# A change to a kernel

A Trainium2 kernel in raw Bass. Each change is traced through the code before it is run; then its result is given, and at the end why.

## The inputs

From the reference program:

~~~python
D_MODEL = 1024
BATCH = 1
SEQ = 256
DEPTH = 1
HEAD_DIM = 64
ATTN_HEADS = 8
ATTN_WIDTH = ATTN_HEADS * HEAD_DIM
ROPE_DIM = HEAD_DIM // 4
ROPE_THETA = 500000.0
DILATED_PATTERNS = ((128, 1), (512, 4), (2048, 16))
HG_HEADS = 4
HG_EXPAND = 128
HG_VDIM = 128
HG_KDIM = HG_HEADS * HG_EXPAND
HG_WIDTH = HG_HEADS * HG_VDIM
HG_CHUNK = 64
MIX_WIDTH = ATTN_WIDTH + HG_WIDTH
IN_SIZES = (ATTN_WIDTH, ATTN_WIDTH, ATTN_WIDTH, HG_KDIM, HG_KDIM, HG_WIDTH, HG_WIDTH)
IN_COLS = sum(IN_SIZES)
D_FF = 2816
EPS = 1e-6
NEG_INF = -1e30
DEPTH_2 = 2
CHUNK = 64
D_A = D_MODEL // 2
S5_H = 16
S5_G = D_A // S5_H
S5_P = 64
DT_MIN = 1e-3
DT_MAX = 1e-1
D_B = D_MODEL - D_A
POOL_WINDOWS = (2, 4, 8, 16)
POOL_GROUPS = len(POOL_WINDOWS)
POOL_C = D_B // POOL_GROUPS
SB_HEADS = 16
SB_HEAD_DIM = D_MODEL // SB_HEADS
SB_BLOCK = 128
N_EXPERTS = 16
N_EXPERT_GROUPS = 4
EXPERTS_PER_GROUP = N_EXPERTS // N_EXPERT_GROUPS
TOP_K = 2
D_EXPERT = 512
PLE_DIM = 256
LN_EPS = 1e-5
F32 = jnp.float32
def setup_inputs(seed=0):
    out = dict(first_inputs(seed))
    for name, value in second_inputs(seed + 1).items():
        if name != "x":
            out[name + "_2"] = value
    return out
def setup_inputs(seed=0):
    import zlib
    import numpy as np
    out = dict(_drawn_inputs(seed))
    spreads = {}
    factors = {'q_norm': 3.985,
     'k_norm': 4.227,
     's5_lambda_re_2': 64.0,
     's5_b_re_2': 3.438,
     'ffn2_norm': 3.438,
     's5_b_im_2': 6.584,
     's5_c_re_2': 2.778,
     's5_c_im_2': 3.234,
     'ln_ffn_g_2': 2.814,
     'ln_ffn_b_2': 2.954}
    for name, (base, spread) in spreads.items():
        noise = np.random.default_rng([zlib.crc32(name.encode()), seed]).standard_normal(out[name].shape)
        drawn = base * np.exp(spread * noise) if base else spread * noise
        out[name] = jnp.asarray(drawn.astype(out[name].dtype))
    for name, factor in factors.items():
        out[name] = (out[name] * factor).astype(out[name].dtype)
    return out
~~~

## The kernel

This version passes the check below. Parts that the changes do not touch are left out, as marked.

~~~python
from contextlib import ExitStack
import math
import numpy as np
import concourse.bass as bass
from concourse import mybir
from concourse.alu_op_type import AluOpType as ALU
F32 = mybir.dt.float32
I32 = mybir.dt.int32
F32R = mybir.dt.float32r
ACT = mybir.ActivationFunctionType
AX = mybir.AxisListType.X
T = 256
D = 1024
ALPHA = 4 ** 0.25
CAP = 64
# ... lines 16 to 21 stand in the diff
PARAMS = [("n1", 8), ("nm", 8), ("n2", 8), ("lb", 8), ("hgn", 1), ("qn", 64), ("kn", 64), ("lre", 16),
          ("lim", 16), ("ldt", 16), ("sd", 4), ("ps", 4), ("rb", 16), ("rw", 128), ("bre", 512), ("bim", 512)]
CONSTS = [("ident", 128), ("ones", 128), ("tri", 128), ("strict", 128), ("neg", 128), ("abias", 384),
          ("hgm", 128), ("seg", 256), ("cos", 16), ("sin", 16), ("invc", 64), ("lower", 16), ("iota", 64)]
def offsets(table):
    at, out = 0, {}
    for name, n in table:
        out[name] = (at, n)
        at += n
    return out, at
class Op:
    def __init__(self, eng, fn, after):
        self.eng, self.fn, self.after = eng, fn, after
# ... lines 35 to 38 left out
        self.flag, self.limit, self.ready = flag, limit, ready
# ... lines 40 to 42 left out
class Queues:
# ... lines 44 to 47 left out
    def put(self, eng, fn, *after):
        flat = []
        def add(x):
            if isinstance(x, (list, tuple)):
                for y in x:
                    add(y)
            elif x is not None:
                x.wanted = True
                flat.append(x)
        add(after)
        op = Op(eng, fn, flat)
        (self.main if eng == "sp" else self.q)[eng].append(op)
# ... lines 60 to 63 left out
    def split(self, flag, limit, ready):
        r = Arms(flag, limit, ready)
        ready.wanted = True
# ... lines 67 to 82 left out
    def number(self, sems):
        for eng, ops in self.main.items():
            n = 0
            def count(ops, n):
                for op in ops:
                    if op.sem is None and op.wanted:
                        n += 1
                        op.sem, op.value = sems[eng], n
                return n
            for op in ops:
                if isinstance(op, Arms):
                    each = [count(arm[eng], n) for arm in op.arms]
                    n = max(each)
                    op.pads[eng] = [(sems[eng], m, n - m) for m in each]
                    op.ends[eng].sem, op.ends[eng].value = sems[eng], n
                else:
                    n = count([op], n)
    def emit(self, eng, handle):
# ... lines 101 to 109 left out
        def run(ops, seen):
            for op in ops:
                if isinstance(op, Arms):
                    wait([op.ready], seen)
                    v = handle.value_load(op.flag, min_val=0, max_val=T)
                    with handle.If(v < op.limit):
                        arm(op, 0, dict(seen))
                    with handle.Else():
                        arm(op, 1, dict(seen))
# ... lines 119 to 123 left out
        def arm(op, which, seen):
            run(op.arms[which][eng], seen)
            sem, at, pad = op.pads[eng][which]
            if pad:
                handle.wait_ge(sem, at)
                handle.sem_inc(sem, pad)
        run(self.main[eng], {})
def build(nc, a):
    Q = Queues()
    ctx = ExitStack()
    with ctx:
        base = -(-nc.sbuf_base // 64) * 64
        mem = [0]
        def place(name, at, cols, dt=F32):
            return nc.alloc_sbuf_tensor_at(name, [128, cols], dt, offset=base + 4 * at)[:, :]
        def sb(name, cols, dt=F32):
            at = mem[0]
            mem[0] += -(-cols // 16) * 16
            return place(name, at, cols, dt)
# ... lines 143 to 145 left out
        whi, wlo = sb("whi", SPLIT * SCOLS, F32R), sb("wlo", SPLIT * SCOLS, F32R)
# ... lines 147 to 160 left out
        FB = 9728
        CS, CM = place("CS", rest, 8192), place("CM", rest + 8192, 1536)
        HS, HF = place("HS", rest + FB, 1024), place("HF", rest + FB + 1024, 1024)
        HTh, HTl = place("HTh", rest + FB + 2048, 1024, F32R), place("HTl", rest + FB + 3072, 1024, F32R)
        TMP = place("TMP", rest + FB + 4096, 2048)
        n_phase = [0]
        def phase(start=0):
            n_phase[0] += 1
            at, tag = [start], f"p{n_phase[0]}_"
            def carve(cols, dt=F32):
                at[0] += cols
                assert at[0] <= rest_cols, (at, rest_cols)
                return place(f"{tag}{at[0]}", rest + at[0] - cols, cols, dt)
            carve.at = at
            return carve
        banks = [ctx.enter_context(nc.psum_tensor(f"pb{i}", [128, 512], F32)) for i in range(8)]
        sems = {e: sem("e_" + e) for e in Q.ENGINES}
        raw_sem = [sem(f"raw{i}") for i in range(RAW)]
        hi_sem = [sem(f"hi{i}") for i in range(SPLIT)]
        lo_sem = [sem(f"lo{i}") for i in range(SPLIT)]
        used_sem = [sem(f"used{i}") for i in range(SPLIT)]
# ... lines 182 to 192 left out
        def small(n):
            at = small_at[0]
            small_at[0] += n
            assert small_at[0] <= 768
            return SM[:, at:at + n]
        def pe(fn, *after):
            return Q.put("pe", fn, *after)
        def act(fn, *after):
            return Q.put("act", fn, *after)
        def dve(fn, *after):
            return Q.put("dve", fn, *after)
        def pool(fn, *after):
            return Q.put("pool", fn, *after)
        n_misc = [0]
        def load(dst, src, *after, eng="act"):
            n_misc[0] += 1
            return Q.fixed(Q.put(eng, lambda e: e.dma_start(dst, src), *after), sem(f"d_m{n_misc[0]}"), 16, 16)
# ... lines 210 to 222 stand in the diff
        def queue_loads():
            for n, src in enumerate(plan):
                dst = raw[:, n % RAW * SCOLS:n % RAW * SCOLS + src.shape[-1]]
                free = Op("dve", None, [])
                if n >= RAW:
                    m = n - RAW
                    Q.fixed(free, lo_sem[m % SPLIT], m // SPLIT + 1)
                op = Q.put("sp", lambda e, dst=dst, src=src: e.dma_start(dst, src), free if n >= RAW else None)
                Q.fixed(op, raw_sem[n % RAW], 16 * (n // RAW + 1), 16)
                loaded.append(op)
        loaded = []
        def split_block():
            n = state["split"]
            state["split"] += 1
            cols, s, r = plan[n].shape[-1], n % SPLIT * SCOLS, n % RAW * SCOLS
# ... lines 238 to 249 stand in the diff
            def __init__(self, src):
                self.n = state["use"]
                state["use"] += 1
                assert plan[self.n].tensor.name == src.tensor.name and plan[self.n].offset == src.offset
                pump()
                assert self.n < state["split"]
                s, cols = self.n % SPLIT * SCOLS, src.shape[-1]
                self.ap = whi[:, s:s + cols], wlo[:, s:s + cols]
                self.here = split_done[self.n]
            def done(self, op):
                used[self.n] = Q.fixed(op, used_sem[self.n % SPLIT], self.n // SPLIT + 1)
# ... lines 261 to 263 left out
        bank_read = [[] for _ in range(8)]
        turn = [0]
        def bank(first=0):
            turn[0] += 1
            b = first + turn[0] % (8 - first)
            w = bank_read[b]
            bank_read[b] = []
            return b, w
# ... lines 272 to 277 left out
        def both(x, f):
            return [f(y) for y in x]
        def split2(dst, src, ready, free=None, scale=None):
            h, l = dst
            if scale is None:
                c = act(lambda e: e.copy(h, src), ready, free)
                return dve(lambda e: e.tensor_tensor(l, src, h.bitcast(F32), ALU.subtract), c)
            c = act(lambda e: e.activation(h, src, ACT.Copy, scale=scale), ready, free)
            return dve(lambda e: e.scalar_tensor_tensor(l, src, scale, h.bitcast(F32), ALU.mult, ALU.subtract), c)
# ... lines 287 to 289 left out
        rw_ready = split2((rwh, rwl), par("rw"), l_par)
        ident_split = act(lambda e: e.copy(identr, ident), l_con)
# ... lines 292 to 294 left out
        def transposes(src3, src_ready, weight, xt_read):
            out = []
            for kp in range(4):
                b, w = bank()
# ... lines 299 to 306 left out
                if weight is None:
                    r = split2([x[:, kp * 512:kp * 512 + 512] for x in (XTh, XTl)], P[:, :], t, xt_read)
                else:
                    for k in range(2):
                        i = 2 * kp + k
                        r = split2(both(XT3, lambda x: x[:, i, :]), P[:, k * 256:k * 256 + 256], [t, r] if k else t,
# ... lines 313 to 315 left out
                pump()
            return out
        def rms_transpose(x_ready, weight, xn_free, xt_read):
# ... lines 319 to 321 left out
                                                               ALU.mult, ALU.add, ss[:, t:t + 1]), x_ready, xn_free)
            s2 = dve(lambda e: e.tensor_scalar(rs, ss, 1.0 / D, 1e-6, ALU.mult, ALU.add), s1)
            s3 = act(lambda e: e.activation(rs, rs, ACT.Sqrt), s2)
            s4 = dve(lambda e: e.reciprocal(rs, rs), s3)
            for t in range(2):
# ... lines 327 to 337 stand in the diff
                W = blk.view(c=2)
                def go(e):
                    for c in range(2):
                        n = 2 * g + c
# ... lines 342 to 353 stand in the diff
                    n = 2 * g + c
                    blk = Block(w13[n])
                    b, w = bank(4)
                    P = banks[b]
                    def up(e, W=both(blk.ap, lambda x: x.rearrange("p (k c f) -> p k c f", k=8, c=2)), P=P):
                        for half in range(2):
                            for k in range(8):
                                i = mm3(e, P[:, half * 256:half * 256 + 256], both(W, lambda x: x[:, k, half, :]),
                                        both(XT3, lambda x: x[:, k, :]), k == 0, k == 7)
                        return i
                    u = pe(up, w, blk.here, xt_ready)
                    blk.done(u)
                    s = n % 4
                    hs, hf = HS[:, s * 256:s * 256 + 256], HF[:, s * 256:s * 256 + 256]
                    sl = act(lambda e, hs=hs, P=P: e.activation(hs, P[:, 0:256], ACT.Silu), u, hs_read[s])
                    if gates is not None:
                        gate, g_ready = gates(g // 2)
                        sl = pool(lambda e, hs=hs, gate=gate: e.tensor_tensor(hs, hs, gate, ALU.mult), sl, g_ready)
                    m = dve(lambda e, hs=hs, hf=hf, P=P: e.tensor_tensor(hf, hs, P[:, 256:512], ALU.mult),
# ... lines 373 to 384 stand in the diff
                x = X3[:, b // 2, (b % 2) * 512:(b % 2) * 512 + 512]
                if scale_x is None:
                    o = dve(lambda e, x=x, b=b: e.scalar_tensor_tensor(x, banks[b][:, :], scale_acc, x, ALU.mult,
                                                                       ALU.add), ready, x_ready)
                else:
# ... lines 390 to 394 left out
        def down_proj(src, lhs3, ready, first=0, kcount=8):
            free = [x for b in range(first, first + 4) for x in bank_read[b]]
            for g in range(kcount // 2):
                blk = Block(src[g])
                def go(e, g=g, W=blk.view(c=2)):
                    for c in range(2):
                        k = 2 * g + c
                        for t in range(2):
                            for h in range(2):
                                i = mm3(e, banks[first + 2 * t + h][:, :],
                                        both(lhs3, lambda x: x[:, k, t * 128:t * 128 + 128]),
                                        both(W, lambda x: x[:, c, h * 512:h * 512 + 512]), k == 0, k == kcount - 1)
# ... lines 407 to 409 left out
                pump()
            return d
        def proj_T(src, rhs3, ready, evac, kcount=8):
            for g in range(src.shape[0]):
                blk = Block(src[g])
                b, w = bank()
                P = banks[b]
                def go(e, W=blk.view(k=kcount), P=P):
                    for c in range(2):
                        for k in range(kcount):
                            i = mm3(e, P[:, c * 256:c * 256 + 256], both(W, lambda x: x[:, k, c * 128:c * 128 + 128]),
                                    both(rhs3, lambda x: x[:, k, :]), k == 0, k == kcount - 1)
# ... lines 422 to 425 left out
                pump()
            return d
        def proj_tok(src, ready, evac):
            b0, w0 = bank()
            b1, w1 = bank()
            ds = [None, None]
            for half in range(2):
                blk = Block(src[half])
                W = blk.view(k=4)
                for t, b in ((0, b0), (1, b1)):
                    def go(e, half=half, t=t, b=b, W=W):
                        for k in range(4):
                            i = mm3(e, banks[b][:, :], both(XT3, lambda x: x[:, 4 * half + k, t * 128:t * 128 + 128]),
                                    both(W, lambda x: x[:, k, :]), half == 0 and k == 0, half == 1 and k == 3)
                        return i
                    ds[t] = pe(go, blk.here, (w0, w1)[t] if half == 0 else None, ready)
                blk.done(ds[1])
                pump()
# ... lines 444 to 449 left out
        def tables(free):
# ... lines 451 to 498 left out
            while n < T:
# ... lines 500 to 534 left out
        plan_ffn(a["ffn1_w13"], a["ffn1_w2"], 11)
        plan_all(a["w_hf"], a["w_hq"], *(a["w_tok"][i] for i in range(5)), a["w_out"])
        plan_ffn(a["ffn2_w13"], a["ffn2_w2"], 11)
        plan_all(a["ab_in"])
        plan.append(a["pool_w"])
        plan.append(a["w_glu"])
        plan_all(a["ab_out"])
        for i in range(2):
            if i:
                plan_all(a["sb_q"], a["sb_k"], a["sb_v"][0], a["sb_v"][1], a["sb_out"])
# ... lines 545 to 551 stand in the diff
        d = ffn(a["ffn1_w13"], a["ffn1_w2"], 11, xt)
        x_ready = add_acc(None, 0.5, d)
        xt = rms_transpose(x_ready, par("nm"), xt, None)
        carve = phase()
        F, Gt, G, E1, E2 = (carve(1024) for _ in range(5))
        qk = [carve(1024), carve(1024)]
        V, HI, SHG = carve(1024), carve(1024), carve(1024)
        qkT = [carve(1024), carve(1024)]
        attS, ksT = G, F
        prev = carve(1536)
        NP = 3
        PB = [carve(384) for _ in range(NP)]
        PT = [carve(384) for _ in range(NP)]
# ... lines 565 to 570 left out
        proj_T(a["w_hf"], XT3, xt, evac_f)
# ... lines 572 to 657 left out
        for h in range(4):
            b, w = bank()
# ... lines 660 to 673 left out
            k = act(lambda e, h=h, P=P: e.copy(ksT[:, h * 256:h * 256 + 256], P[:, 256:512]), rd[-1])
# ... lines 675 to 677 left out
        for c in range(3):
            b, w = bank()
# ... lines 680 to 687 left out
            if c == 0:
                s = act(lambda e, P=P: e.copy(prev[:, 0:512], P[:, :]), t)
# ... lines 690 to 699 left out
        for tt in range(2):
            b, w = bank()
# ... lines 702 to 731 left out
        def rec_transposes():
            for hp in range(2):
                b, w = bank()
# ... lines 735 to 743 left out
                r = split2([x[:, (4 + 2 * hp) * 256:(6 + 2 * hp) * 256] for x in (XTh, XTl)], P[:, :], t, p_last,
# ... lines 745 to 749 left out
        for i in range(2):
            q3 = qk[i].rearrange("p (t d) -> p t d", t=2)
            for gp in range(2):
                b, w = bank()
# ... lines 754 to 762 left out
                r = act(lambda e, i=i, gp=gp, P=P: e.copy(qkT[i][:, gp * 512:gp * 512 + 512], P[:, :]), t)
# ... lines 764 to 770 left out
        def scores(h):
            r = slice((h % 2) * 64, (h % 2) * 64 + 64)
            hp = h // 2
            b, w = bank()
# ... lines 775 to 795 left out
        def turn_p(h, ready):
            p = PB[h % NP]
            b, w = bank()
# ... lines 799 to 805 left out
            r = act(lambda e: e.copy(PT[h % NP], P[:, 0:384]), t, pt_free[h % NP])
# ... lines 807 to 809 left out
        def pv(h, ready):
            if h % 2 == 0:
                pv_bank[0] = bank()
# ... lines 813 to 823 left out
            if h % 2:
                r = split2(both(XT3, lambda x: x[:, h // 2, :]), P[:, 0:256], t, p_last)
# ... lines 826 to 840 left out
        xt = rms_transpose(x_ready, par("n2"), None, None)
        d = ffn(a["ffn2_w13"], a["ffn2_w2"], 11, xt)
# ... lines 843 to 869 left out
        def state_space(xt):
            carve = phase(FB)
            uT, vT = XN[:, 0:1024], XN[:, 1024:2048]
            yh, yl = carve(1024, F32R), carve(1024, F32R)
            ygs = [x.rearrange("p (k t) -> p k t", k=4) for x in (yh, yl)]
            NB = 2
            at0 = carve.at[0]
            BU, PA, PBB, WW = ([carve(512) for _ in range(NB)] for _ in range(4))
# ... lines 878 to 884 left out
            def evac(g, P, d):
                dst = (uT, vT)[g // 2][:, (g % 2) * 512:(g % 2) * 512 + 512]
                got[g] = act(lambda e: e.copy(dst, P[:, :]), d)
                return [got[g]]
            p_last = proj_T(a["ab_in"], XT3, xt, evac)
# ... lines 890 to 905 left out
            lv = split2((yh, yl), vT, level)
# ... lines 907 to 909 left out
            for gp in range(2):
                b, w = bank()
                P = banks[b]
                def go(e, gp=gp, P=P):
                    for k in range(2):
                        g = 2 * gp + k
                        i = mm3(e, P[:, k * 256:k * 256 + 256], both(pw, lambda x: x[:, g, :]),
                                both(ygs, lambda x: x[:, g, :]), True, True)
                    return i
                t = pe(go, w, blk.here, lv)
                for k in range(2):
                    g = 2 * gp + k
                    r = split2(both(XT3, lambda x: x[:, 4 + g, :]), P[:, k * 256:k * 256 + 256], [t, r] if k else t,
# ... lines 923 to 926 left out
            pump()
# ... lines 928 to 930 left out
            free = [dict() for _ in range(NB)]
# ... lines 932 to 934 left out
            def first(j):
                q, r = j // 4, slice(32 * (j % 4), 32 * (j % 4) + 32)
                f = free[j % NB]
                b, w = bank()
# ... lines 939 to 946 left out
                cp = act(lambda e: e.copy(bu, P[:, :]), t, f.get("pe", bufs_free))
# ... lines 948 to 951 left out
                w1 = dve(lambda e: e.tensor_tensor(ww[:, 0:256], pA[:, 0:256], pA[:, 256:512], ALU.add), m1,
                         f.get("ww"))
                w2 = pool(lambda e: e.tensor_tensor(ww[:, 256:512], pB[:, 0:256], pB[:, 256:512], ALU.subtract),
# ... lines 955 to 957 left out
                z2 = dve(lambda e: e.tensor_tensor_scan(zz[:, 256:512], rj, ww[:, 256:512], 0.0, ALU.mult, ALU.add),
                         w2)
                f["ww"] = z2
                a1 = dve(lambda e: e.tensor_tensor(p1, zz, csj, ALU.mult), z2, w2)
# ... lines 962 to 965 left out
            def second(j, ready):
                q = j // 4
                if j % 4 == 0:
                    y_bank[0] = bank()
# ... lines 970 to 980 left out
                if j % 4 == 3:
# ... lines 982 to 985 left out
                    yg_done.append(split2(both(ygs, lambda x: x[:, q, :]), yg3[:, q, :], s))
            for j in range(17):
                if j < 16:
                    if y_bank[0] is not None and (turn[0] + 1) % 8 == y_bank[0][0]:
                        turn[0] += 1
# ... lines 991 to 998 left out
            cat_done = list(pool_done)
            for mp in range(2):
                b, w = bank()
                P = banks[b]
                def go(e, mp=mp, P=P):
                    for c in range(2):
                        m = 2 * mp + c
                        for k in range(4):
                            i = mm3(e, P[:, c * 256:c * 256 + 256], both(wg, lambda x: x[:, k, m * 128:m * 128 + 128]),
                                    both(ygs, lambda x: x[:, k, :]), k == 0, k == 3)
# ... lines 1009 to 1015 left out
                cat_done.append(split2([x[:, mp * 512:mp * 512 + 512] for x in (XTh, XTl)], dst, s))
            blk.done(t)
            pump()
            return down_proj(a["ab_out"], XT3, cat_done), cat_done
        def stick_breaking(xt):
            carve = phase()
            qT, kT, V = carve(2048), carve(2048), carve(2048)
            NB = 3
            ZS = [carve(384) for _ in range(NB)]
            EE = [carve(384) for _ in range(NB)]
            LL = [carve(384) for _ in range(NB)]
            WW = [carve(384) for _ in range(NB)]
# ... lines 1028 to 1039 left out
            proj_T(a["sb_q"], XT3, xt, evac_q)
            proj_T(a["sb_k"], XT3, xt, evac_k)
            for h in range(2):
                def evac_v(t, P, d, h=h):
                    r = act(lambda e: e.copy(V3[:, t, h * 512:h * 512 + 512], P[:, :]), d)
                    got["v"].append(r)
                    return [r]
                p_last = proj_tok(a["sb_v"][h], xt, evac_v)
# ... lines 1048 to 1053 left out
            def head_a(h):
                r, hp, i = slice((h % 2) * 64, (h % 2) * 64 + 64), h // 2, h % NB
                b, w = bank()
# ... lines 1057 to 1070 left out
            def head_b(h, ready):
                i = h % NB
                b, w = bank()
# ... lines 1074 to 1088 left out
            def head_c(h, ready):
                i, hv = h % NB, slice(h * 64, h * 64 + 64)
                if h % 2 == 0:
                    pvb[0] = bank()
# ... lines 1093 to 1101 left out
                if h % 2:
                    r = split2(both(XT3, lambda x: x[:, h // 2, :]), P[:, 0:256], t, p_last)
# ... lines 1104 to 1117 left out
        low = con("lower").rearrange("p (i j) -> p i j", i=4)
        def router(xt):
            carve = phase(2048)
            cmp1, cmp2 = carve(128), carve(128)
            b, w = bank()
            P = banks[b]
            rw2 = both((rwh, rwl), lambda x: x.rearrange("p (k e) -> p k e", k=8))
            def go(e):
                for t in range(2):
                    for k in range(8):
                        i = mm3(e, P[:, t * 16:t * 16 + 16], both(XT3, lambda x: x[:, k, t * 128:t * 128 + 128]),
                                both(rw2, lambda x: x[:, k, :]), k == 0, k == 7)
                return i
            t = pe(go, w, xt, rw_ready)
# ... lines 1132 to 1140 left out
            def ranks(v, groups, out, s):
                vj = v.unsqueeze(2).to_broadcast([128, groups, 4, 4])
                vi = v.unsqueeze(3).to_broadcast([128, groups, 4, 4])
                lw = low.unsqueeze(1).to_broadcast([128, groups, 4, 4])
                x, y = c1[:, 0:groups, :, :], c2[:, 0:groups, :, :]
# ... lines 1146 to 1163 left out
            b, w = bank()
# ... lines 1165 to 1167 left out
                    i = mm(e, P[:, 0:16], con("ones"), mask.rearrange("p (t e) -> p t e", t=2)[:, t, :], t == 0, t == 1)
                return i
            t = pe(go, w, gates_ready, l_con)
            s = dve(lambda e: e.tensor_reduce(wsum[:, 0:1], P[:, 0:16], AX, ALU.max), t, gates_ready)
            bank_read[b] = [s]
            return gates_ready, dve(lambda e: e.tensor_copy(flag, wsum[:, 0:1]), s)
# ... lines 1174 to 1179 stand in the diff
            def go(e):
                for t in range(2):
                    i = e.transpose(P[0:16, t * 128:t * 128 + 128], g3[:, t, :], ident)
                return i
            t = pe(go, w, gates_ready)
            gt_done = dve(lambda e: e.tensor_copy(gT[0:16, :], P[0:16, 0:256]), t, x_split[1], ple_done)
            bank_read[b] = [gt_done]
            ready = []
            for ep in range(8):
                b, w = bank(4)
# ... lines 1190 to 1192 left out
                        x = 2 * ep + k
                        i = mm(e, P[:, k * 256:k * 256 + 256], ident[0:16, x:x + 1].to_broadcast([16, 128]),
                               gT[0:16, :], True, True)
                    return i
                t = pe(go, w, gt_done)
                r = act(lambda e, ep=ep, P=P: e.copy(GG[:, 512 * ep:512 * ep + 512], P[:, :]), t, x_split[1],
# ... lines 1199 to 1205 stand in the diff
            carve(2048)
            Pm = carve(2048, F32R)
            SG = carve(4096, F32R)
            XG = [carve(2048, F32R) for _ in range(2)]
            PD = place(f"pairs{i}", rest + carve.at[0] - 2048, 4096, F32R)
            Y = carve(1024, F32R), carve(1024, F32R)
            S = [carve(512) for _ in range(2)]
            hs = [carve(128) for _ in range(2)]
            HP = [carve(256, F32R) for _ in range(2)]
            slot_gate = carve(16)
            mask2 = mask.rearrange("p (t e) -> p t e", t=2)
            b, w = bank(4)
# ... lines 1218 to 1228 left out
            oh = []
            for t in range(2):
                at = rank[:, 16 * t:16 * t + 16].unsqueeze(2).to_broadcast([128, 16, 64])
                oh.append(dve(lambda e, t=t, at=at: e.tensor_tensor(P4[:, t, :, :], iota, at, ALU.is_equal), s, ple_done))
            Pm3 = Pm.rearrange("p (t n) -> p t n", t=2)
            SG3 = SG.rearrange("p (x t) -> p x t", x=16)
            X2 = both(x_split[0], lambda x: x.rearrange("p (t d) -> p t d", t=2))
            XG5 = [x.rearrange("p (r k h n) -> p k r h n", r=2, k=8, h=2) for x in XG]
            xg_ready = {}
            PD3 = PD.rearrange("p (t x n) -> p t x n", t=2, x=16)
            PD5 = PD.rearrange("p (t x h n) -> p t x h n", t=2, x=16, h=2)
            pd = [eng(lambda e, t=t, copy=copy: copy(e)(PD5[:, t, :, :, :], P4[:, t, :, :].bitcast(F32).unsqueeze(2)
                                                        .to_broadcast([128, 16, 2, 64])), oh[t], ple_done)
                  for t, eng, copy in ((0, act, lambda e: e.copy), (1, dve, lambda e: e.tensor_copy))]
            def gather(e, P, p, ks):
                for n, k in enumerate(ks):
                    for t in range(2):
                        for x in range(2):
                            j = mm(e, P[:, n * 128:n * 128 + 128], X2[x][:, t, k * 128:k * 128 + 128],
                                   Pm3[:, t, p * 128:p * 128 + 128], t == 0 and x == 0, t == 1 and x == 1)
                return j
            def gathered(p, ks, P, ready):
                src = P.rearrange("p (k r n) -> p k r n", r=2, n=64)
                dst = [XG5[p % 2][:, ks[0]:ks[-1] + 1, :, x, :] for x in range(2)]
                c = act(lambda e: e.copy(dst[0], src), ready)
                return c, lambda *after: xg_ready.setdefault(p, []).append(dve(lambda e: e.tensor_tensor(
                    dst[1], src, dst[0].bitcast(F32), ALU.subtract), c, *after))
            for half in range(2):
                b, w = bank(4)
                ks = range(4 * half, 4 * half + 4)
                t = pe(lambda e, P=banks[b], ks=ks: gather(e, P, 0, ks), w, oh, x_split[1])
                gathered(0, ks, banks[b][:, :], t)[1]()
                bank_read[b] = [xg_ready[0][-1]]
            sg_ready = []
            for q in range(8):
                b, w = bank(4)
                def go(e, q=q, P=banks[b]):
                    for k in range(2):
                        for t in range(2):
                            j = mm(e, P[:, k * 256 + t * 128:k * 256 + t * 128 + 128], PD3[:, t, 2 * q + k, :], identr,
                                   True, True)
                    return j
                t = pe(go, w, pd, ident_split)
                dst = SG[:, q * 512:q * 512 + 512]
                if q % 2:
                    c = act(lambda e, dst=dst, P=banks[b]: e.copy(dst, P[:, :]), t, ple_done)
                else:
                    c = dve(lambda e, dst=dst, P=banks[b]: e.tensor_copy(dst, P[:, :]), t, ple_done)
                bank_read[b] = [c]
                sg_ready.append(c)
            b, w = bank(4)
            def go(e, P=banks[b]):
                for x in range(16):
                    for t in range(2):
                        j = mm(e, P[:, x * 16:x * 16 + 16], PD3[:, t, x, :].bitcast(F32), gat[:, 16 * t:16 * t + 16],
                               t == 0, t == 1)
                return j
            t = pe(go, w, pd)
            sg_ready.append(dve(lambda e, P=banks[b]: e.tensor_copy(slot_gate, P[:, 0:256:17]), t, ple_done))
            bank_read[b] = [sg_ready[-1]]
            acc_free = [x for b in range(4) for x in bank_read[b]]
            y_ready = [[x for b in (4, 5) for x in bank_read[b]]]
            h_ready, spread_at = {}, [None]
            def up(g, c, w):
                blk = Block(w13[2 * g + c])
                p, r = g // 4, g // 2 % 2
                P = banks[6 + g % 2]
                W = blk.view(k=8)
                def go(e):
                    for k in range(8):
                        rows = XG[p % 2][:, (8 * r + k) * 128:(8 * r + k) * 128 + 128]
                        mm(e, P[:, c * 256:c * 256 + 256], rows, W[0][:, k, :], k == 0, False)
                        j = mm(e, P[:, c * 256:c * 256 + 256], rows, W[1][:, k, :], False, k == 7)
                    return j
                u = pe(go, w, blk.here, xg_ready[p])
                blk.done(u)
                return u
            def fold(g, copied):
                P = banks[6 + g % 2]
                ks = range(2 * (g % 4), 2 * (g % 4) + 2)
                more = g < 28
                def go(e):
                    for v in range(2):
                        for c in range(2):
                            j = mm(e, P[:, (2 * v + c) * 64:(2 * v + c) * 64 + 64],
                                   S[g % 2][:, (2 * c + v) * 128:(2 * c + v) * 128 + 128], ident2, True, True)
                    return gather(e, P[:, 256:512], g // 4 + 1, ks) if more else j
                f = pe(go, copied, id2_ready)
                x = hs[g % 2]
                c = s = act(lambda e: e.activation(x, P[:, 0:128], ACT.Silu), f)
                if more:
                    c, low = gathered(g // 4 + 1, ks, P[:, 256:512], f)
                m = dve(lambda e: e.tensor_tensor(x, x, P[:, 128:256], ALU.mult), s, c)
                bank_read[6 + g % 2] = [m]
                parts = HP[g % 2].rearrange("p (c h n) -> p h c n", c=2, h=2)
                h_ready[g] = split2((parts[:, 0, :, :], parts[:, 1, :, :]), x.rearrange("p (c n) -> p c n", c=2), m)
                if more:
                    low()
                    bank_read[6 + g % 2].append(xg_ready[g // 4 + 1][-1])
            def down(g):
                blk = Block(w2[g])
                W = blk.view(c=2)
                def go(e):
                    for c in range(2):
                        for h in range(2):
                            for x in range(2):
                                j = mm(e, banks[4 + h][:, :], HP[g % 2][:, c * 128:c * 128 + 128],
                                       W[x][:, c, h * 512:h * 512 + 512], g % 2 == 0 and c == 0 and x == 0,
                                       g % 2 == 1 and c == 1 and x == 1)
                    return j
                d = pe(go, blk.here, h_ready[g], y_ready[-1] if g % 2 == 0 else None)
                blk.done(d)
                if g % 2:
                    x = g // 2
                    y_ready.append([split2([y[:, h * 512:h * 512 + 512] for y in Y], banks[4 + h][:, :], d,
                                           [sg_ready, spread_at[0]], slot_gate[:, x:x + 1]) for h in range(2)])
            def spread(x):
                def go(e):
                    for t in range(2):
                        for h in range(2):
                            for y in range(2):
                                j = mm(e, banks[2 * t + h][:, :], SG3[:, x, t * 128:t * 128 + 128],
# ... lines 1351 to 1369 stand in the diff
            p3 = bp.view(k=2)
            d2 = down_proj(a["ple_proj"][i], p3, [bp.here], 4, 2)
            out = []
            for b in range(4):
                dst = ple[:, b * 512:b * 512 + 512]
                s = act(lambda e, b=b, dst=dst: e.activation(dst, banks[b][:, :], ACT.Sigmoid), d1)
                bank_read[b] = [s]
                m = dve(lambda e, b=b, dst=dst: e.tensor_tensor(dst, dst, banks[4 + b][:, :], ALU.mult), s, d2)
                bank_read[4 + b] = [m]
                x = X3[:, b // 2, (b % 2) * 512:(b % 2) * 512 + 512]
                out.append(dve(lambda e, x=x, dst=dst: e.scalar_tensor_tensor(x, x, ALPHA, dst, ALU.mult, ALU.add), m))
            bp.done(m)
            pump()
# ... lines 1383 to 1389 stand in the diff
            after = dict(state)
            Q.enter(arms, 1)
            state.update(kept[0])
            for x in (used, split_done):
                x.clear()
# ... lines 1395 to 1408 stand in the diff
            if i == 0:
                d, xn_free = state_space(xt)
            else:
                d, xn_free = stick_breaking(xt), x_ready
            x_ready = add_acc(ALPHA, None, d, xt)
            x_ready = layer_norm(2 * i, x_ready, xn_free)
            XL = place(f"x_low{i}", rest, 2048, F32R)
            xt = transposes(X3, x_ready, None, None)
            gates_ready, flag_ready = router(xt)
# ... lines 1418 to 1426 stand in the diff
        Q.fixed(Q.put("sp", lambda e: e.dma_start(a["out"], X3), x_ready), s_out, 16, 16)
        Q.number(sems)
        block = ctx.enter_context(nc.Block())
        @block.sync
        def _(e):
# ... lines 1432 to 1470 left out
def _layout(inp):
# ... lines 1472 to 1480 left out
    def ffn(w1, w3):
        n = w1.shape[1] // 128
        return np.stack([cols(w, 128).reshape(n, 128, 8, 128) for w in (w1, w3)], axis=3).reshape(n, 128, 2048)
# ... lines 1484 to 1511 left out
    for n in ("ffn1", "ffn2"):
        o[n + "_w13"] = ffn(x[n + "_w1"][0], x[n + "_w3"][0])
# ... lines 1514 to 1531 left out
    o["moe_w13"] = np.stack([np.concatenate([ffn(x["moe_w1_2"][i, e], x["moe_w3_2"][i, e]) for e in range(16)])
                             for i in range(2)])
    o["moe_w2"] = np.stack([np.concatenate([rows(x["moe_w2_2"][i, e], 2) for e in range(16)]) for i in range(2)])
# ... lines 1535 to 1547 left out
~~~

## The check

Each version is built for the chip and then run in the instruction-level simulator with its race detector on. The run must end, and the outputs must be finite and agree with the reference within bounds. A version can fail by a data race, a semaphore race, a deadlock, NaN or inf, wrong values, a read of memory that it has not written, or a refusal by the build. The simulator fills memory that was never written with NaN and refuses most reads of bytes that still belong to an earlier tile. The race detector takes semaphore waits and drains, with what follows from them, as order. Queue order serves between TensorE's matmuls and transposes, except in the row-tile case below; on another engine it does not order a compute instruction's write after an earlier compute instruction's read, whatever the distance. It also counts as data races, when nothing orders them, two engines on one PSUM bank and 32-partition quadrant, reads included; two matmuls from different row tiles of one tiling mode into one bank and quadrant; and two Pool instructions in which different Q7 cores both read or both write the same 16 partitions, the cores being counted from each operand's start partition. A wait on an engine's compute instruction covers its earlier compute instructions. Most reads of SBUF or PSUM bytes last written under another tensor's name are refused, padding included.

## Change 1, to the kernel above

~~~diff
--- before.py
+++ after.py
@@ -16,6 +16,7 @@
 RAW = 4
 SPLIT = 4
 AHEAD = 2
+SHARE = 2
 SCOLS = 2048
 TWO_PI = 2 * math.pi
 MAGIC = 1.5 * 2.0 ** 23
@@ -210,13 +211,19 @@
         plan = []
         state = {"split": 0, "use": 0}
         split_done, used = {}, {}
-        pool_turn, pool_share = [0], [0]
-        def plan_ffn(w13, w2, groups):
+        ahead = [SPLIT]
+        slow = set()
+        def plan_ffn(w13, w2, groups, lag=1, share=0):
+            def plan_w2(g):
+                if share and g % share == share - 1:
+                    slow.add(len(plan))
+                plan.append(w2[g])
             for g in range(groups):
                 plan.extend([w13[2 * g], w13[2 * g + 1]])
-                if g:
-                    plan.append(w2[g - 1])
-            plan.append(w2[groups - 1])
+                if g >= lag:
+                    plan_w2(g - lag)
+            for g in range(groups - lag, groups):
+                plan_w2(g)
         def plan_all(*srcs):
             for x in srcs:
                 plan.extend(x[i] for i in range(x.shape[0]))
@@ -238,12 +245,11 @@
             x, h, l = raw[:, r:r + cols], whi[:, s:s + cols], wlo[:, s:s + cols]
             c = act(lambda e: e.copy(h, x), loaded[n], used.get(n - SPLIT))
             Q.fixed(c, hi_sem[n % SPLIT], n // SPLIT + 1)
-            pool_turn[0] += 1
-            eng = pool if pool_share[0] and pool_turn[0] % pool_share[0] == 0 else dve
+            eng = pool if n in slow else dve
             c = eng(lambda e: e.tensor_tensor(l, x, h.bitcast(F32), ALU.subtract), c)
             split_done[n] = Q.fixed(c, lo_sem[n % SPLIT], n // SPLIT + 1)
-        def pump():
-            while state["split"] < min(len(plan), state["use"] + AHEAD) and (
+        def pump(more=0):
+            while state["split"] < min(len(plan), state["use"] + ahead[0] + more) and (
                     state["split"] < SPLIT or state["split"] - SPLIT in used):
                 split_block()
         class Block:
@@ -327,11 +333,13 @@
                 ready.append(dve(lambda e, t=t: e.tensor_scalar(XN3[:, t, :], X3[:, t, :], rs[:, t:t + 1], None,
                                                                 ALU.mult), s4))
             return transposes(XN3, ready, weight, xt_read)
-        hs_read, hf_read, ht_read = [None] * 4, [None] * 4, [None] * 4
-        def ffn(w13, w2, groups, xt_ready, gates=None):
+        hs_read, hf_read = [None] * 4, [None] * 4
+        def ffn(w13, w2, groups, xt_ready, gates=None, lag=1, HT=(HTh, HTl), first_read=None):
             acc_free = [x for b in range(4) for x in bank_read[b]]
             total = 2 * groups
-            hTs = both((HTh, HTl), lambda x: x.rearrange("p (s t) -> p s t", s=4))
+            slots = 2 * lag + 2
+            hTs = both(HT, lambda x: x.rearrange("p (s t) -> p s t", s=slots))
+            ht_read = [first_read] * slots
             ready = {}
             def down(g):
                 blk = Block(w2[g])
@@ -342,12 +350,12 @@
                         for t in range(2):
                             for h in range(2):
                                 i = mm3(e, banks[2 * t + h][:, :],
-                                        both(hTs, lambda x: x[:, n % 4, t * 128:t * 128 + 128]),
+                                        both(hTs, lambda x: x[:, n % slots, t * 128:t * 128 + 128]),
                                         both(W, lambda x: x[:, c, h * 512:h * 512 + 512]), n == 0, n == total - 1)
                     return i
                 d = pe(go, ready[2 * g], ready[2 * g + 1], blk.here, acc_free if g == 0 else None)
                 blk.done(d)
-                ht_read[2 * g % 4] = ht_read[(2 * g + 1) % 4] = d
+                ht_read[2 * g % slots] = ht_read[(2 * g + 1) % slots] = d
                 return d
             for g in range(groups):
                 for c in range(2):
@@ -373,12 +381,15 @@
                             sl, hf_read[s])
                     hs_read[s] = m
                     bank_read[b] = [m]
-                    ready[n] = hf_read[s] = split2(both(hTs, lambda x: x[:, s, :]), hf, m, ht_read[s])
+                    ready[n] = hf_read[s] = split2(both(hTs, lambda x: x[:, n % slots, :]), hf, m, ht_read[n % slots])
                     pump()
-                if g:
-                    d = down(g - 1)
+                if g >= lag:
+                    down(g - lag)
                     pump()
-            return down(groups - 1)
+            for g in range(groups - lag, groups):
+                d = down(g)
+                pump()
+            return d
         def add_acc(scale_x, scale_acc, ready, x_ready=None):
             out = []
             for b in range(4):
@@ -545,7 +556,7 @@
             plan_all(a["ple_gate"][i])
             plan.append(a["p"][i])
             plan_all(a["ple_proj"][i])
-            plan_ffn(a["moe_w13"][i], a["moe_w2"][i], 32)
+            plan_ffn(a["moe_w13"][i], a["moe_w2"][i], 32, 2, SHARE)
         queue_loads()
         x_ready = [l_x]
         xt = rms_transpose(x_ready, par("n1"), None, None)
@@ -1174,6 +1185,8 @@
         def dense_experts(i, xt, gates_ready, x_split, ple_done):
             carve = phase()
             GG, gT = carve(4096), carve(256)
+            HT = carve(1536, F32R), carve(1536, F32R)
+            assert carve.at[0] <= FB
             b, w = bank(4)
             P = banks[b]
             g3 = gat.rearrange("p (t e) -> p t e", t=2)
@@ -1199,7 +1212,8 @@
                         ple_done)
                 bank_read[b] = [r]
                 ready.append(r)
-            ffn(a["moe_w13"][i], a["moe_w2"][i], 32, xt, lambda x: (GG[:, 256 * x:256 * x + 256], ready[x // 2]))
+            ffn(a["moe_w13"][i], a["moe_w2"][i], 32, xt, lambda x: (GG[:, 256 * x:256 * x + 256], ready[x // 2]),
+                2, HT, ple_done)
         def sparse_experts(i, gates_ready, x_split, ple_done):
             w13, w2 = a["moe_w13"][i], a["moe_w2"][i]
             carve = phase()
@@ -1351,19 +1365,23 @@
                                        Y[y][:, h * 512:h * 512 + 512], x == 0 and y == 0, x == 15 and y == 1)
                     return j
                 spread_at[0] = pe(go, y_ready[x + 1], acc_free if x == 0 else None)
-            for g in range(32):
-                b = 6 + g % 2
-                w, bank_read[b] = bank_read[b], []
-                up(g, 0, w)
-                u = up(g, 1, None)
-                copied = act(lambda e, g=g: e.copy(S[g % 2], banks[6 + g % 2][:, :]), u)
-                if g:
-                    down(g - 1)
-                if g % 2 and g > 1:
-                    spread(g // 2 - 1)
-                fold(g, copied)
-            down(31)
+            copied = {}
+            for g in range(34):
+                if g < 32:
+                    b = 6 + g % 2
+                    w, bank_read[b] = bank_read[b], []
+                    up(g, 0, w)
+                if 1 <= g <= 32:
+                    fold(g - 1, copied[g - 1])
+                if g < 32:
+                    u = up(g, 1, None)
+                    copied[g] = act(lambda e, g=g: e.copy(S[g % 2], banks[6 + g % 2][:, :]), u)
+                if g >= 2:
+                    down(g - 2)
+                if g % 2 == 0 and g >= 4:
+                    spread(g // 2 - 2)
             spread(15)
+            pump(SPLIT)
         def ple_term(i, ple, xt):
             d1 = down_proj(a["ple_gate"][i], XT3, xt, 0)
             bp = Block(a["p"][i])
@@ -1383,7 +1401,7 @@
             return out
         def experts(i, xt, gates_ready, flag_ready, x_split, ple_done):
             arms = Q.split(flag[0:1, 0:1], CAP + 1, flag_ready)
-            kept = dict(state), dict(used), dict(split_done), [list(x) for x in bank_read], list(turn), list(pool_turn)
+            kept = dict(state), dict(used), dict(split_done), [list(x) for x in bank_read], list(turn)
             Q.enter(arms, 0)
             sparse_experts(i, gates_ready, x_split, ple_done)
             last = state["use"] - 1
@@ -1395,14 +1413,14 @@
             used.update(kept[1])
             split_done.update(kept[2])
             bank_read[:] = kept[3]
-            turn[:], pool_turn[:] = kept[4], kept[5]
-            hs_read[:], hf_read[:], ht_read[:] = [ple_done] * 4, [ple_done] * 4, [ple_done] * 4
+            turn[:] = kept[4]
+            hs_read[:], hf_read[:] = [ple_done] * 4, [ple_done] * 4
             dense_experts(i, xt, gates_ready, x_split, ple_done)
-            pump()
+            pump(SPLIT)
             assert state == after, (state, after)
             ends = list(Q.leave(arms).values()) + [used[last]]
             bank_read[:] = [ends] * 8
-            hs_read[:], hf_read[:], ht_read[:] = [None] * 4, [None] * 4, [None] * 4
+            hs_read[:], hf_read[:] = [None] * 4, [None] * 4
             return ends
         for i in range(2):
             xt = transposes(X3, x_ready, None, None)
@@ -1418,9 +1436,9 @@
             x_split = (XNr, XL), split2((XNr, XL), Xs, x_ready)
             ple = place(f"ple{i}", rest + 2048 + 256, 2048)
             ple_done = ple_term(i, ple, [xt, x_split[1]])
-            pool_share[0] = 4
+            ahead[0] = AHEAD
             ends = experts(i, xt, gates_ready, flag_ready, x_split, ple_done)
-            pool_share[0] = 0
+            ahead[0] = SPLIT
             x_ready = add_acc(None, 1.0, ends)
             x_ready = layer_norm(2 * i + 1, x_ready, ends)
         s_out = sem("d_out")
~~~

### Trace

1. Hunks in order.
   - `SHARE = 2` is a constant.
   - `ahead` and `slow` replace `pool_turn`/`pool_share`. `plan_ffn` takes `lag` and `share`.
   - `split_block` picks Pool by plan index. `pump(more)` changes depth. Touched: `whi`/`wlo` slots, `hi_sem`, `lo_sem`, `used_sem`.
   - `ffn` gets `slots = 2*lag+2`, a local `ht_read`, `HT` and `first_read`, and delays `down` by `lag`.
   - MoE plans use lag 2, share 2.
   - Dense arm: new `HT` of 2 x 1536 columns.
   - Sparse arm: loop of 34 trips with order `up(g,0)`, `fold(g-1)`, `up(g,1)`, copy, `down(g-2)`, `spread`, then `pump(SPLIT)`.
   - `experts`: state saving, resets, `pump(SPLIT)`. `ahead[0]` is set to 2 around it.

2. Plan order against use order. With lag 2 the plan is w13[0..3], w13[4], w13[5], w2[0], and so on, ending with w2[30], w2[31] after w13[63] and w2[29].
   - Dense: g=0,1 have no down, g=2 runs `down(0)`, and g=31 runs `down(29)`. The tail loop runs 30 and 31.
   - Sparse: g=2 runs `down(0)`, g=31 runs `down(29)`, g=32 and 33 run 30 and 31.
   - Both match, so the assert in `Block.__init__` on name and offset holds.

3. Could Pool choice differ between arms and unbalance `lo_sem`? `slow.add(len(plan))` runs before the append, so it is a plan index and both arms use the same one. On one slot, low part n waits for its high copy. That copy waits for `used.get(n - SPLIT)`, an op that comes behind `split_done[n-4]`. Increments from DVE and Pool on `lo_sem[n % 4]` are therefore ordered.

4. Could deeper `pump` lock the queues? After the first four, a split is queued only when `state["split"] - SPLIT in used`, so its wait names an op already queued. Every such wait points backwards. Loads are on their own queue and wait for low part n-4. No cycle appears.

5. `assert state == after`. After the last block all blocks below `use` are used. `pump(SPLIT)` allows up to use+6, but the `in used` test stops it at use+4, or at len(plan). Both arms end with the same number. The extra four splits increment fixed semaphores equally in both arms.

6. `ffn` slots. For ffn1 and ffn2, lag 1 gives 4 slots of 256 in 1024 columns. For dense, 6 slots of 256 fill 1536. Block n=6 reuses slot 0 at g=3, after `down(0)` at g=2 set `ht_read[0]`. The act write waits on that op. `ready[n]` is the DVE low write, which follows the act high write, so `down` sees both halves.

7. Dense `HT` placement: GG 0..4096, gT ..4352, HT 4352..5888 and 5888..7424, all below FB = 9728. `ple` occupies 2304..4352, so there is no overlap. Earlier occupants (CS, or V and ZS) are read before the mixer's output is formed. The first writes wait on `first_read = ple_done`, which lies after that output. ffn2's lost wait on ffn1's downs is covered by `add_acc(None, 0.5, d)` leading through `xt` to every `up`.

8. Sparse banks 6 and 7. `up(g,*)` is in bank 6+g%2 and `fold(g-1)` is in the other bank, so the start flag of `fold(g-1)` cannot clear bits of group g. `up(g+1,0)` takes the bank of `fold(g-1)` with the reads `fold(g-1)` left in `bank_read`. `fold(g)` waits on `copied[g]`, the act read of its bank. Bank order holds.

9. `S[g % 2]`: `copied[g+2]` waits on `up(g+2,1)`, which follows `fold(g)` in TensorE program order. The Trainium skill's tensor-engine page says matmuls start and complete in program order, so the reuse is covered.

10. `XG`: who writes the rows that `up` reads? `fold(g)` with `more` gathers pair `g // 4 + 1`, chunks `ks = range(2*(g%4), 2*(g%4)+2)`. Pair 1 is filled thus: fold(0) k=0,1; fold(1) k=2,3; fold(2) k=4,5; fold(3) k=6,7. `up(4,0)` has p=1, r=0 and reads `XG[1][:, (8*r+k)*128 : ...]` for k = 0..7.

11. New loop by hand.
   - g=1: up(1,0), fold(0), up(1,1).
   - g=2: up(2,0), fold(1), up(2,1), down(0).
   - g=3: up(3,0), fold(2), up(3,1), down(1).
   - g=4: up(4,0), then fold(3).
   So at `up(4,0)` the list `xg_ready[1]` holds three ops (folds 0, 1, 2). `put` flattens its arguments at once, so `up(4,0)` does not wait on the fourth op. A later append does not help.

12. Might k=6,7 still arrive in time? The gather matmuls of fold(3) stand behind `up(4,0)` in the TensorE queue, and `gathered`'s act copy waits on that fold. The write comes after the read on every schedule. For the same reason the pair is ordered read then write, so it is no data race.

13. What do those bytes hold? XG[1] starts at carve column 10240 (2048 skipped, Pm, SG 4096, XG[0] 2048). For r=0, k=6,7 are columns 11008..11264. That range lies inside `HF` (FB+1024 = 10752 to 11776), written by ffn2 under that name; the state-space carves from FB also cover this area. Only chunks 0..5 have been written under XG[1]'s name. Only the pair-0 gather before the loop is written ahead, and it goes to XG[0].

14. Later pairs: `up(8,0)` reads XG[0] chunks 6,7 still holding pair 0's tokens, giving wrong finite values. That would come second.

15. Is this arm taken? It runs when the largest expert load is below CAP+1 = 65. 256 tokens times 2 over 16 experts average 32, so the sparse arm is probable in at least one layer. The actual counts cannot be formed from the print.

16. Weighing. Plan order, semaphores, dense slots and PSUM banks close. The one fault is `up(4,0)` queued ahead of `fold(3)`, certain on every schedule once the sparse arm runs. Its first effect should be a refused read of bytes still holding another tensor's data. Wrong values at pair 2 rank behind it, and the run should stop first.

Verdict before the run: it reads memory that it has not written, or goes out of bounds (chance of passing: 4 in 100).

### Result

The version read memory that it had not written, or went out of bounds.

~~~text
RuntimeError: Attempt to read data for sbuf tensor p4_12288_111 (id: 68) accessed memory that's potentially conflicting with
  - pairs0_112 (line 139, 
~~~

## Trying a fix

Steps 10 to 12 found it. `p4_12288_111` is `XG[1]`, columns 10240 to 12288; `pairs0_112` is `PD`, from 10240, the last writer where step 13 named `HF`. The message is cut after `line 139,`. `fold(g - 1)` must precede `up(g, 0, w)` at every pair start.

~~~diff
--- before.py
+++ after.py
@@ -1368,9 +1368,11 @@
             copied = {}
             for g in range(34):
+                if g and g % 4 == 0:
+                    fold(g - 1, copied[g - 1])
                 if g < 32:
                     b = 6 + g % 2
                     w, bank_read[b] = bank_read[b], []
                     up(g, 0, w)
-                if 1 <= g <= 32:
+                if g % 4 and g < 32:
                     fold(g - 1, copied[g - 1])
                 if g < 32:
~~~

At g = 4, 8, up to 28, all four `xg_ready` entries exist before `up(g, 0, w)`. Each of the 32 folds still runs once, `fold(31)` at g = 32. Banks 6 and 7 stay separate, and `down(g - 3)` still precedes the fold that rewrites its `HP` and `hs`. Columns and block order are unchanged. The remaining risk is a fault later in the run that the refused read hid; a pass looks likely. Chance of passing: 88 in 100.

The patched version passed the check.

The run confirms the patch: it cures the fault at all seven later pair starts, for the high and the low parts of the chunks. It was not run on a chip. It gives up the placing of `fold(g - 1)` between the two `up` calls on trips 4, 8, up to 28. The cause's "must precede" is too strong: only the gather of the pair's last chunks has to come before `up(g, 0, w)`. No other printed place needs mending.

## Why change 1 failed

The deciding rule is the check's: most reads of bytes last written under another tensor's name are refused, and the matmul read in `up(4,0)` is one of them. The older loop queued `fold(g, copied)` at the end of trip g, so fold(3) preceded `up(4,0)` and was in its wait list.

A chip would be harmed too (not run): by the Trainium skill's tensor-engine page matmuls run in program order, so `up(4,0)` would multiply stale one-hot data.

The trace in hindsight. Steps 10 to 12 are the deciding ones, and they hold.

Step 13 is false in taking `HF` or the state-space carves as the last owner: `PD`, columns 10240..14336, was written over that range later.

Step 5 is false in "The extra four splits": `Block` has already split to use+2 and the `in used` test stops at use+4, so there are two, and none once the plan has ended.

Step 7 is incomplete in "V and ZS": `EE[0]`, 7296..7680, also meets `HT`, which ends at 7424.

Step 15 left open whether the sparse arm runs; the message, naming its buffers, settles it.

Step 14's second fault, `up(8,0)` before fold(7), is cured by the same lines: the patched version queues fold(7) first on trip 8.

To carry over. When a software-pipelined loop moves a producing step behind part of the next trip, check at each buffer change that the last piece is queued before the first reader and is covered by what that reader waits for. Name the stale bytes' owner by adding up every overlay placed there, explicit `place` calls included, and taking the one written last.
